# A change to a kernel

A Trainium2 kernel in raw Bass. Each change is traced through the code before it is run; then its result is given, and at the end why.

## The inputs

From the reference program:

~~~python
D_MODEL = 1024
BATCH = 1
SEQ = 256
DEPTH = 2
CHUNK = 64
N_A_LAYERS = DEPTH // 2
N_B_LAYERS = DEPTH - N_A_LAYERS
GMLP_BLOCK = 128
GMLP_WIDTH = D_MODEL
GMLP_GROUPS = 8
GMLP_GROUP_DIM = GMLP_WIDTH // GMLP_GROUPS
N_HEADS = 16
HEAD_DIM = D_MODEL // N_HEADS
LEFT_CHUNKS = 8
BAND = (LEFT_CHUNKS + 1) * CHUNK
PAD = LEFT_CHUNKS * CHUNK
REL_CLIP = 128
REL_SIZE = 2 * REL_CLIP + 1
D_FF = ((8 * D_MODEL // 3 + 127) // 128) * 128
CONV_WIDTH = 3
EPS = 1e-6
NEG_INF = -1e30
PLE_DIM = 256
SB_HEADS = 8
SB_HEAD_DIM = 64
SB_WIDTH = SB_HEADS * SB_HEAD_DIM
RW_HEADS = 8
RW_HEAD_DIM = 64
RW_WIDTH = RW_HEADS * RW_HEAD_DIM
RW_DECAY_LORA = 64
RW_AAA_LORA = 64
RW_GATE_LORA = 160
RW_GN_EPS = 64e-5
RW_IN = 3 * RW_WIDTH + RW_DECAY_LORA + RW_AAA_LORA + RW_GATE_LORA
HYB_IN = 3 * SB_WIDTH + RW_IN
HYB_OUT = SB_WIDTH + RW_WIDTH
MLA_HEADS = 16
MLA_NOPE = 64
MLA_ROPE = 32
MLA_V = 64
MLA_Q_RANK = 384
MLA_KV_RANK = 256
MLA_DOWN = MLA_Q_RANK + MLA_KV_RANK + MLA_ROPE
def setup_inputs(seed=0):
    out = dict(first_inputs(seed))
    for name, value in second_inputs(seed + 1).items():
        if name != "x":
            out[name + "_2"] = value
    return out
def setup_inputs(seed=0):
    import zlib
    import numpy as np
    out = dict(_drawn_inputs(seed))
    spreads = {}
    factors = {'a_v_norm_g': 5.007,
     'a_b_s': 7.592,
     'kv_norm_g': 8.0,
     'b_norm_g': 8.0,
     'f_conv_b': 5.26,
     'ffn_conv_b_2': 8.0,
     'ple_gate_norm_2': 5.866,
     'rw_a0_2': 4.227,
     'rw_k_k_2': 2.999,
     'rw_ln_w_2': 3.168,
     'rw_ln_b_2': 8.0,
     'mla_q_norm_2': 8.0,
     'mla_kv_norm_2': 5.198}
    for name, (base, spread) in spreads.items():
        noise = np.random.default_rng([zlib.crc32(name.encode()), seed]).standard_normal(out[name].shape)
        drawn = base * np.exp(spread * noise) if base else spread * noise
        out[name] = __import__('jax').numpy.asarray(drawn.astype(out[name].dtype))
    for name, factor in factors.items():
        out[name] = (out[name] * factor).astype(out[name].dtype)
    return out
~~~

## The kernel

This version passes the check below. Parts that the changes do not touch are left out, as marked.

~~~python
from contextlib import ExitStack
import numpy as np
import concourse.bass as bass
from concourse import mybir
F32 = mybir.dt.float32
F32R = mybir.dt.float32r
I32 = mybir.dt.int32
ALU = mybir.AluOpType
ACT = mybir.ActivationFunctionType
AX_X = mybir.AxisListType.X
P = 128
T = 256
D = 1024
KD = D // P
FF = 2816
KF = FF // P
PAIRS = KF // 2
CHUNK = 16 * P
RING = 4
AHEAD = 3
EPS = 1e-6
GN_EPS = 64e-5
NEG = -1e30
HCON = 6 * 128 + 6 * 64
HEADS = 16
RBLK = 4
RCH = 64
NRCH = T // RCH
MLA_SCALE = 96 ** -0.5
DECAY = -float(np.exp(np.float64(-0.5)))
_PLAN = [("gm_u", 2), ("gm_v", 4), ("gm_w", 2), ("gm_o", 4), ("up0", 22), ("dn0", 11),
         ("at_k", 4), ("at_q", 4), ("at_v", 4), ("at_o", 4), ("up1", 22), ("dn1", 11),
         ("hy", 14), ("hy_o", 4), ("up2", 22), ("dn2", 11), ("pl_p0", 1), ("pl_g0", 4),
         ("ml_d", 3), ("ml_k", 2), ("ml_v", 1), ("ml_q", 3), ("ml_o", 4),
         ("up3", 22), ("dn3", 11), ("pl_p1", 1), ("pl_g1", 4)]
C0, NCH = {}, 0
for _name, _n in _PLAN:
    C0[_name] = NCH
    NCH += _n
_VECS = [("a_norm", 8), ("a_vnorm", 8), ("kv_norm", 8), ("b_norm", 8), ("f_norm0", 8), ("f_norm1", 8),
         ("cw0", 132), ("cw1", 132), ("cb0", 44), ("cb1", 44), ("fin1", 8),
         ("at_norm0", 8), ("at_norm1", 8), ("ff_norm0", 8), ("ff_norm1", 8),
         ("cw2", 66), ("cw3", 66), ("cb2", 22), ("cb3", 22),
         ("pl_norm0", 8), ("pl_norm1", 8), ("pl_gnorm0", 8), ("pl_gnorm1", 8),
         ("rw_mu", 15), ("rw_a0", 4), ("rw_kk", 4), ("rw_ka", 4), ("rw_rk", 4), ("rw_lnw", 4), ("rw_lnb", 4),
         ("q_norm", 3), ("c_norm", 2), ("fin2", 8),
         ("eps", 1), ("gn_eps", 1), ("freq", 1), ("turn", 1), ("phase", 1), ("ln256", 1)]
VC, NV = {}, 0
# ... lines 49 to 66 stand in the diff
def source(c):
    if c < 2:
        return c + 4
    if c < 6:
        return c - 2
    if C0["at_q"] <= c < C0["at_q"] + 4:
        return c + 4
    if C0["at_v"] <= c < C0["at_v"] + 4:
        return c - 4
    if c in (C0["hy"] + 9, C0["hy"] + 10):
        return 2 * C0["hy"] + 19 - c
    if C0["ml_d"] <= c < C0["ml_d"] + 3:
        return C0["ml_d"] + (c - C0["ml_d"] + 1) % 3
    if C0["ml_k"] <= c < C0["ml_q"]:
        return c + 3
    if C0["ml_q"] <= c < C0["ml_o"]:
        return c - 3
    return c
LOOPED = ((2, C0["at_q"] // RING), ((C0["at_o"] + RING - 1) // RING, (C0["hy"] + 9) // RING),
          ((C0["hy"] + 10) // RING + 1, C0["ml_d"] // RING),
          ((C0["ml_o"] + RING - 1) // RING, NCH // RING), (NCH, NCH))
BY_ACT = (0, 1, 2, 8, 9, 11, 13, 12, 14, 15, 16, 17, 19, 20, 21)
BY_DVE = (3, 4, 5, 6, 7, 8, 10, 14, 16, 18)
EVACS = {4: 2}
MADE_AT = {12: 13, 13: 12, 10: 11, 11: 10}
def build(nc, stream, x_t, vecs, wst, bsp, rel, hyc, w0, lora, mlc, pos, p_t, out):
    with ExitStack() as ctx:
        def sem(name):
            return ctx.enter_context(nc.semaphore(name))
        def sb(name, shape, dt=F32, where=ctx):
            return where.enter_context(nc.sbuf_tensor(name, shape, dt))
        raw = [sb(f"raw{i}", [P, CHUNK]) for i in range(RING)]
        w_hi = [sb(f"w_hi{i}", [P, CHUNK], F32R) for i in range(RING)]
        sb("lo_offset", [P, 32])
        w_lo = [sb(f"w_lo{i}", [P, CHUNK], F32R) for i in range(RING)]
        hT = sb("hT", [P, KD, T])
        vec = sb("vec", [P, NV])
        eye_ones = sb("eye_ones", [P, 2 * P])
        rs = sb("rs", [P, T])
# ... lines 106 to 110 left out
        with ExitStack() as ph:
            xt = sb("xt", [P, KD, T], where=ph)
            xA = sb("xA", [P, KD, 2, T], F32R, ph)
# ... lines 114 to 153 left out
            stats, heads_out = (at_st, ml_st), (xA, xB)
# ... lines 155 to 180 left out
        ps = ctx.enter_context(nc.psum_tensor("ps", [P, 8, 512], F32))
        eye, ones = eye_ones[:, 0:P], eye_ones[:, P:2 * P]
        def half(bank, h):
            return ps[:, bank, T * h:T * h + T]
# ... lines 185 to 201 left out
        chunk_used = sem("chunk_used")
# ... lines 203 to 205 left out
        h_updated = sem("h_updated")
# ... lines 207 to 210 left out
        rs_made = sem("rs_made")
        gate_half, tail_sq = sem("gate_half"), sem("tail_sq")
# ... lines 213 to 217 left out
        raw_hi = sem("raw_hi")
        raw_lo = sem("raw_lo")
        raw_scaled = sem("raw_scaled")
# ... lines 221 to 228 left out
        down_bank = sem("down_bank")
# ... lines 230 to 276 left out
        def early_tile(n):
            return xB if n in (N_FF1, N_HY, N_ML) else xA
# ... lines 279 to 289 left out
        class Chunk:
            def __init__(self, first, it=None):
                self.first, self.it, self.slot = first, it, first % RING
            def count(self, more):
                return self.first + more if self.it is None else self.it * RING + (self.first + more)
            def landed(self):
                n = 16 * (self.first // RING + 1)
                return n if self.it is None else self.it * 16 + n
            def ahead(self):
                if self.it is None and self.first + AHEAD >= NCH:
                    return None
                return Chunk(self.first + AHEAD, self.it)
# ... lines 302 to 306 left out
        def wait_up(eng, g):
            if g in ends_chunk:
                eng.wait_ge(chunk_used, ends_chunk[g] + 1)
# ... lines 310 to 312 left out
        def _(sp):
# ... lines 314 to 341 left out
            for b in range(4):
                sp.wait_ge(xt_made, FINAL_XT + b + 1)
# ... lines 344 to 346 left out
        def _(pool):
# ... lines 348 to 361 left out
            pool.wait_ge(h_updated, 8)
# ... lines 363 to 377 left out
            pool.wait_ge(h_updated, 16)
            pool.dma_start(hcon[:], hyc[:, 2 * P:]).then_inc(hy_landed, 16)
            pool.dma_start(w0b, bass.AP(w0.tensor, 0, [[0, P], [1, 512]])).then_inc(hy_landed, 16)
            pool.wait_ge(x_lo_made, 5 * (OUT_HY + 1))
            pool.dma_start(lora_w[:], lora).then_inc(lora_landed, 16)
            add_squares(N_FF2)
            pool.wait_ge(h_updated, 20)
# ... lines 385 to 388 left out
            add_squares(N_PL0)
            add_squares(N_ML)
            add_squares(N_FF3)
            pool.wait_ge(h_updated, 32)
            pool.dma_start(pl_in[:], p_t[1]).then_inc(p_landed, 16)
            add_squares(N_PL1)
            add_squares(N_FIN2)
        @block.scalar
        def _(act):
            own = Own(act, act_own)
            def split_hi(c):
# ... lines 400 to 402 left out
                at_least(act, chunk_used, c.count(1 - RING))
# ... lines 404 to 413 left out
            def square(n, b, preload=True):
                if b == 0 and preload:
                    nc.scalar.preload_act_table_set("natural_log_exp_and_others")
                act.wait_ge(h_updated, 4 * (n - 1) + b + 1)
# ... lines 418 to 425 left out
            def root_norm(n):
                act.wait_ge(ss_summed, n + 1)
                inverse_root(rs[:], half(4, 0), D, rs_made)
# ... lines 429 to 432 left out
            def round_x(o, dst):
                for u in range(len(UNITS)):
                    round_unit(o, dst, u)
# ... lines 436 to 443 left out
            def ffn(f, n):
# ... lines 445 to 460 left out
                def pair(q, par, cu, cg, first=False, second=False):
# ... lines 462 to 467 left out
                    if both:
                        act.wait_ge(chunk_used, cu.count(1))
                        if first:
                            act.wait_ge(raw_scaled, SCALED_AT[n] + 1)
# ... lines 472 to 479 left out
                    act.wait_ge(chunk_used, cg.count(1))
                    if first:
                        act.wait_ge(raw_scaled, SCALED_AT[n] + 2)
# ... lines 483 to 508 left out
            def exponent(a, m):
                act.wait_ge(max_made, KD * a + m + 1)
                pr, st = probs[a][m % 3], stats[a]
                for i in range(2):
                    for t, (lo, hi) in enumerate(((0, P), (P, 384))):
# ... lines 514 to 558 left out
            def gelu(g):
                act.wait_ge(chunk_used, g + 1)
# ... lines 561 to 565 left out
                else:
                    act.wait_ge(raw_scaled, g + 1 if g < 2 else g - 3)
# ... lines 568 to 582 left out
            for u in range(4):
                round_unit(OUT_GATED, xB, u)
            gelu(7)
            round_unit(OUT_GATED, xB, 4)
            split_and_square("gm_o", N_FF0)
            round_x(OUT_FF0, xB)
# ... lines 589 to 593 left out
            round_x(OUT_KV, xB)
            early = EARLY[N_AT][1]
            for g in range(1, early):
                split_hi(Chunk(C0["at_k"] + g).ahead())
            def qkv_copy(g):
                act.wait_ge(chunk_used, C0["at_k"] + g + 1)
# ... lines 600 to 607 left out
            for g in range(5):
                if g >= early:
                    split_hi(Chunk(C0["at_k"] + g).ahead())
                else:
                    act.wait_ge(raw_scaled, SCALED_AT[N_AT] + g + 1)
                qkv_copy(g)
                if g == early - 1:
                    round_x(OUT_Q, xA)
# ... lines 616 to 655 left out
            round_x(OUT_FF1, xA)
# ... lines 657 to 667 left out
            inverse_root(rs[:], rs[:], 1, rs_made)
            split_hi(Chunk(c0 + 1).ahead())
            round_x(OUT_HY, xA)
# ... lines 671 to 690 left out
            def hy_copy(g):
                act.wait_ge(chunk_used, c0 + g + 1)
                if g < EARLY[N_HY][1]:
                    act.wait_ge(raw_scaled, SCALED_AT[N_HY] + g + 1)
# ... lines 695 to 782 left out
            for i, dst in ((8, 1), (9, 4), (11, 10), (13, 2), (12, 1), (14, 4), (15, 10), (16, 11), (17, 2), (19, 10),
                           (20, 7), (21, 1)):
                copy_product(i, dst)
            for b in range(2):
                act.wait_ge(g_proj, b + 1)
                nc.scalar.activation(slot[4][:, 2 * b:2 * b + 2, :],
                                     ps[:, 3, :].rearrange("p (b t) -> p b t", b=2), ACT.Copy).then_inc(g_out, 1)
            act.wait_ge(ch_y, 1)
            for b in range(2):
                nc.scalar.activation(slot[12][:, 2 * b:2 * b + 2, :],
                                     ps[:, 4 + b, :].rearrange("p (b t) -> p b t", b=2), ACT.Copy).then_inc(y_made, 1)
            for b in range(2):
                act.wait_ge(yc_made, b + 1)
                nc.scalar.activation(slot[13][:, 2 * b:2 * b + 2, :], slot[12][:, 2 * b:2 * b + 2, :],
                                     ACT.Square).then_inc(y_sq, 1)
            for b in range(2):
                act.wait_ge(y_var, b + 1)
                own.mark(nc.scalar.activation(slot[14][:, 2 * b:2 * b + 2, :],
                                              ps[:, b, :].rearrange("p (b t) -> p b t", b=2), ACT.Ln,
                                              bias=col("gn_eps")))
                own.wait()
                nc.scalar.activation(slot[14][:, 2 * b:2 * b + 2, :], slot[14][:, 2 * b:2 * b + 2, :], ACT.Exp,
                                     scale=-0.5).then_inc(y_rstd, 1)
            for b in range(2):
                act.wait_ge(ro_made, b + 1)
                nc.scalar.activation(xB[:, 4 + 2 * b:6 + 2 * b, 0, :], slot[15][:, 2 * b:2 * b + 2, :],
                                     ACT.Copy).then_inc(ro_hi, 1)
            co = C0["hy_o"]
            nc.scalar.preload_act_table_set("natural_log_exp_and_others")
            split_hi(Chunk(co + 1).ahead())
            square(N_FF2, 0, preload=False)
            split_hi(Chunk(co + 2).ahead())
            for b in range(1, 4):
                square(N_FF2, b)
            split_hi(Chunk(co + 3).ahead())
            split_hi(Chunk(co + 4).ahead())
            root_norm(N_FF2)
# ... lines 820 to 829 stand in the diff
                    else:
                        act.wait_ge(chunk_used, c0 + 1)
                    nc.scalar.activation(pl_sq[:, 2 * b:2 * b + 2, :], ps[:, b, :].rearrange("p (b t) -> p b t", b=2),
                                         ACT.Square).then_inc(e_evac, 1)
                split_hi(Chunk(c0).ahead())
                act.wait_ge(e_ss, i + 1)
                inverse_root(pl_rb[:], half(5, 1), D, e_rs)
                for g in range(4):
                    c = Chunk(c0 + 1 + g)
                    if g < 3:
# ... lines 840 to 852 stand in the diff
                                         ACT.Sigmoid).then_inc(g_on, 1)
                    if g == 3:
                        nc.scalar.preload_act_table_set("natural_log_exp_and_others")
                    for b in ((), (0,), (1,), (2, 3))[g]:
                        square(n + 1, b, preload=False)
                split_hi(c.ahead())
                root_norm(n + 1)
            ple(0)
            c0 = C0["ml_d"]
            def split_nope_hi(c):
                act.wait_ge(raw_landed[c.slot], c.landed())
                act.wait_ge(chunk_used, c.count(1 - RING))
                nc.scalar.activation(packed(w_hi[c.slot]), nope(raw[c.slot]), ACT.Copy).then_inc(hi_made, 1)
            def latent(s):
                act.wait_ge(raw_scaled, SCALED_AT[N_ML] + s + 1)
                b, n = ((2, 2), (4, 1), (0, 2))[s]
                two = ps[:, s, 0:n * T].rearrange("p (b t) -> p b t", b=n)
                nc.scalar.activation(xt[:, b:b + n, :], two, ACT.Square).then_inc(c_evac, 1)
                for k, h in ((((2, 0),), (), ((0, 0), (1, 1)))[s]):
                    nc.scalar.activation(xA[:, k, 0, :], half(s, h), ACT.Copy, scale=col("q_norm", k)).then_inc(lq_hi, 1)
                if s < 2:
                    nc.scalar.activation(xA[:, 3 + s, 0, :], half(s, 1 - s), ACT.Copy,
                                         scale=col("c_norm", s)).then_inc(kv_hi, 1)
            def latent_roots():
                act.wait_ge(c_ss, 2)
                own.mark(nc.scalar.activation(ml_tok[:, 0:2], ps[:, 4, 0:2], ACT.Ln, bias=col("eps"), scale=1.0 / 384))
                own.mark(nc.scalar.activation(ml_tok[:, 2:4], ps[:, 4, 2:4], ACT.Copy))
                own.wait()
                nc.scalar.activation(ml_tok[:, 0:2], ml_tok[:, 0:2], ACT.Exp, scale=-0.5).then_inc(c_rs, 1)
            def v_copy(i):
                wait_up(act, 8 + i)
                t, n = divmod(i, 2)
                nc.scalar.activation(ml_v[:, t, 512 * n:512 * n + 512], ps[:, V_BANK[i], :], ACT.Copy,
                                     scale=ml_tok[:, 2 + t:3 + t]).then_inc(ml_evac, 1)
            def q_copy(m):
                wait_up(act, 12 + m)
                for i in range(2):
# ... lines 890 to 945 left out
            split_and_square("ml_o", N_FF3)
            round_x(OUT_FF3, xB)
            ffn(3, N_FF3)
            ple(1)
        @block.vector
        def _(dve):
# ... lines 952 to 955 left out
            def split_lo(c):
                if c is None:
                    return
                dve.wait_ge(hi_made, c.count(1))
                nc.vector.tensor_tensor(w_lo[c.slot][:], raw[c.slot][:], w_hi[c.slot][:].bitcast(F32),
                                        ALU.subtract).then_inc(lo_made, 1)
            def root(n):
                dve.wait_ge(rs_made, n + 1)
# ... lines 964 to 995 left out
            def scale_x(o, dst, gain):
                for k in range(KD):
                    nc.vector.scalar_tensor_tensor(out=xt[:, k, :], in0=hT[:, k, :],
                                                   scalar=col(gain, k), in1=rs[:],
                                                   op0=ALU.mult, op1=ALU.mult).then_inc(xt_made, 1)
                    if k in rest_after:
                        rest_x(o, dst, rest_after[k])
                rest_x(o, dst, 4)
# ... lines 1004 to 1011 left out
            def scale_early(n, i, c, bank):
                dve.wait_ge(chunk_used, c + 1)
                two = ps[:, bank, :].rearrange("p (b t) -> p b t", b=2)
                nc.vector.tensor_tensor(two, two, rs[:].unsqueeze(1).broadcast_to([P, 2, T]),
                                        ALU.mult).then_inc(raw_scaled, 1)
            def add_quarter(b, bank):
                nc.vector.tensor_tensor(hT[:, 2 * b:2 * b + 2, :], hT[:, 2 * b:2 * b + 2, :],
                                        ps[:, bank, :].rearrange("p (b t) -> p b t", b=2),
                                        ALU.add).then_inc(h_updated, 1)
            def add_projection(name, n, banks=(4, 5, 6, 7)):
                for g in range(4):
                    split_lo(Chunk(C0[name] + g).ahead())
                    dve.wait_ge(chunk_used, C0[name] + g + 1)
# ... lines 1025 to 1030 left out
            def ffn(f, n):
# ... lines 1032 to 1049 left out
                def product(q, par):
# ... lines 1051 to 1054 left out
                    else:
                        up = ps[:, 2 * par, :].rearrange("p (b t) -> p b t", b=2)
                        if isinstance(q, int) and q == 0:
                            dve.wait_ge(raw_scaled, SCALED_AT[n] + 1)
# ... lines 1059 to 1065 left out
                def pair(q, par, cu, cg, first=False, second=False):
                    product_first = second and f == 2
                    if first:
                        for i in range(2):
                            scale_early(n, i, c0 + i, i)
# ... lines 1071 to 1107 left out
                for b in range(4):
                    if b < 3:
                        dve.wait_ge(down_bank, 3 * f + b + 1)
                    else:
                        dve.wait_ge(chunk_used, d0 + PAIRS)
# ... lines 1113 to 1127 left out
            def biased_max(a, m, bias, sign, by=None):
# ... lines 1129 to 1132 left out
                for i in range(2):
                    for t, (lo, hi) in enumerate(((0, P), (P, 384))):
# ... lines 1135 to 1144 left out
            def normalise(a, m):
# ... lines 1146 to 1148 left out
                for i in range(2):
                    for t, (lo, hi) in enumerate(((0, P), (P, 384))):
# ... lines 1151 to 1179 left out
            root(N_GM)
            for g in range(2):
                scale_early(N_GM, g, g, g)
# ... lines 1183 to 1199 left out
            scale_early(N_GM, 2, 6, 2)
            for k in range(KD):
                if k == 6:
                    scale_early(N_GM, 3, 7, 3)
# ... lines 1204 to 1216 left out
                if k in rest_after:
                    rest_x(OUT_GATED, xB, rest_after[k])
            rest_x(OUT_GATED, xB, 4)
            split_lo(Chunk(7).ahead())
            add_projection("gm_o", N_FF0)
            root(N_FF0)
            scale_x(OUT_FF0, xB, "f_norm0")
            ffn(0, N_FF0)
            root(N_AT)
            refine(rs[:], half(4, 0), D, at_pr[0][:, 0, 0:T])
            scale_x(OUT_KV, xB, "kv_norm")
            early = EARLY[N_AT][1]
            def at_max(m):
                biased_max(0, m, lambda i, t: at_bias[:, 2 * m + i, P * (1 - t):T], -1.0)
            scale_early(N_AT, 0, C0["at_k"], 0)
            scale_early(N_AT, 1, C0["at_k"] + 1, 1)
            split_lo(Chunk(C0["at_k"] + 1).ahead())
            scale_early(N_AT, 2, C0["at_k"] + 2, 2)
            dve.wait_ge(x_lo_made, 5 * OUT_Q)
            scale_x(OUT_Q, xA, "b_norm")
# ... lines 1237 to 1272 left out
            root(N_FF1)
            scale_x(OUT_FF1, xA, "f_norm1")
# ... lines 1275 to 1278 left out
            link(nc.vector.scalar_tensor_tensor(out=rs[:], in0=half(4, 1), scalar=1.0 / D, in1=fin_rs[:], op0=ALU.mult,
                                                op1=ALU.mult))
            nc.vector.tensor_tensor(rs[:], rs[:], fin_rs[:], ALU.mult).then_inc(fin_mean, 1)
            split_lo(Chunk(c0).ahead())
            nc.vector.tensor_scalar(om_mu[:], col("rw_mu", 0, 15), -1.0, 1.0, ALU.mult, ALU.add).then_inc(mu_ready, 1)
            root(N_HY)
            link(nc.vector.tensor_tensor(rs[:], rs[:], fin_rs[:], ALU.mult))
            scale_x(OUT_HY, xA, "at_norm0")
# ... lines 1287 to 1318 left out
            for g in range(3):
                scale_early(N_HY, g, c0 + g, g)
# ... lines 1321 to 1454 left out
            for b in range(2):
                dve.wait_ge(y_mean, b + 1)
                y = slot[12][:, 2 * b:2 * b + 2, :]
                nc.vector.tensor_tensor(y, y, ps[:, b, :].rearrange("p (b t) -> p b t", b=2), ALU.subtract).then_inc(yc_made, 1)
            dve.wait_ge(yc_made, 2)
            for k in range(RBLK):
                own.mark(nc.vector.scalar_tensor_tensor(out=slot[15][:, k, :], in0=slot[12][:, k, :],
                                                        scalar=col("rw_lnw", k), in1=slot[4][:, k, :], op0=ALU.mult,
                                                        op1=ALU.mult))
            dve.wait_ge(bonus_made, 6)
            for b in range(2):
                own.wait()
                dve.wait_ge(y_rstd, b + 1)
                y = slot[15][:, 2 * b:2 * b + 2, :]
                link(nc.vector.tensor_tensor(y, y, slot[14][:, 2 * b:2 * b + 2, :], ALU.mult))
                nc.vector.tensor_tensor(y, y, slot[9][:, 2 * b:2 * b + 2, :], ALU.add).then_inc(ro_made, 1)
            for b in range(2):
                dve.wait_ge(ro_hi, b + 1)
                nc.vector.tensor_tensor(xB[:, 4 + 2 * b:6 + 2 * b, 1, :], slot[15][:, 2 * b:2 * b + 2, :],
                                        xB[:, 4 + 2 * b:6 + 2 * b, 0, :].bitcast(F32), ALU.subtract).then_inc(ro_lo, 1)
            co = C0["hy_o"]
            for g in range(4):
                if g == 1 or g == 2:
                    split_lo(Chunk(co + g).ahead())
                dve.wait_ge(chunk_used, co + g + 1)
                if g == 0:
                    dve.wait_ge(fin_scaled, KD)
                add_quarter(g, 4 + g)
                if g:
                    rest_early(N_FF2, g - 1)
            rest_early(N_FF2, 3)
            fold_squares(N_FF2)
            split_lo(Chunk(co + 3).ahead())
            split_lo(Chunk(co + 4).ahead())
            root(N_FF2)
            scale_x(OUT_FF2, xB, "ff_norm0")
# ... lines 1491 to 1508 stand in the diff
                        own.wait()
                    added = nc.vector.tensor_tensor(pl_sq[:, to:to + 2, :], pl_sq[:, to:to + 2, :],
                                                    pl_sq[:, by:by + 2, :], ALU.add)
                    if by:
                        own.mark(added)
                added.then_inc(e_folded, 1)
                split_lo(Chunk(c0).ahead())
                dve.wait_ge(e_rs, i + 1)
                for k in range(KD):
                    own.mark(nc.vector.scalar_tensor_tensor(out=pl_e[:, k, :], in0=half(k // 2, k % 2),
# ... lines 1519 to 1531 stand in the diff
                                            ALU.add).then_inc(h_updated, 1)
                    if g == 1:
                        split_lo(Chunk(c0 + 3).ahead())
                    if i and g:
                        dve.wait_ge(h_updated, 4 * n + g + 1)
                        for k in (range(4), (4, 5))[g - 1]:
                            gained(k)
                    if n + 1 in EARLY and g:
                        rest_early(n + 1, g - 1)
                if n + 1 in EARLY:
                    rest_early(n + 1, 3)
                    fold_squares(n + 1)
                split_lo(c.ahead())
            ple(0)
            root(N_ML)
            c0 = C0["ml_d"]
            def split_nope_lo(c):
                dve.wait_ge(hi_made, c.count(1))
                nc.vector.tensor_tensor(packed(w_lo[c.slot]), nope(raw[c.slot]), packed(w_hi[c.slot]).bitcast(F32),
                                        ALU.subtract).then_inc(lo_made, 1)
            def rest_query(nth, k, s, h):
                dve.wait_ge(lq_hi, nth)
                nc.vector.scalar_tensor_tensor(out=xA[:, k, 1, :], in0=half(s, h), scalar=col("q_norm", k),
                                               in1=xA[:, k, 0, :].bitcast(F32), op0=ALU.mult,
                                               op1=ALU.subtract).then_inc(lq_lo, 1)
            def query_root():
                dve.wait_ge(c_rs, 2)
                y, tmp = ml_tok[:, 0:2], ml_tok[:, 4:6]
                link(nc.vector.tensor_tensor(tmp, y, y, ALU.mult))
                link(nc.vector.scalar_tensor_tensor(out=tmp, in0=ps[:, 4, 0:2], scalar=EPS * 384, in1=tmp, op0=ALU.add,
                                                    op1=ALU.mult))
                link(nc.vector.tensor_scalar(tmp, tmp, 0.5 / 384, -1.5, ALU.mult, ALU.add))
                link(nc.vector.tensor_tensor(y, y, tmp, ALU.mult))
            def k_scale(m):
                wait_up(dve, m)
                nc.vector.tensor_tensor(ml_k[:, m, :], half(K_BANK[m], 0), ml_rs[1], ALU.mult).then_inc(k_evac, 1)
# ... lines 1568 to 1577 left out
            scale_early(N_ML, 0, c0, 0)
            scale_early(N_ML, 1, c0 + 1, 1)
            for s in range(2):
                dve.wait_ge(kv_hi, s + 1)
                nc.vector.scalar_tensor_tensor(out=xA[:, 3 + s, 1, :], in0=half(s, 1 - s), scalar=col("c_norm", s),
                                               in1=xA[:, 3 + s, 0, :].bitcast(F32), op0=ALU.mult,
# ... lines 1584 to 1588 left out
            scale_early(N_ML, 2, c0 + 2, 2)
# ... lines 1590 to 1637 left out
            add_projection("ml_o", N_FF3, O_BANK)
            root(N_FF3)
            scale_x(OUT_FF3, xB, "ff_norm1")
            ffn(3, N_FF3)
            ple(1)
            own.wait()
            root(N_FIN2)
            for b in range(4):
                nc.vector.tensor_tensor(xt[:, 2 * b:2 * b + 2, :], pl_sq[:, 2 * b:2 * b + 2, :],
                                        rs[:].unsqueeze(1).broadcast_to([P, 2, T]), ALU.mult).then_inc(xt_made, 1)
        @block.tensor
        def _(pe):
# ... lines 1650 to 1679 left out
            def sum_folded(n):
                pe.wait_ge(sq_folded, FOLD_AT[n] + 1)
                plain(half(4, 0), ones, xt[:, 6, :], True, False)
                last = plain(half(4, 0), ones, xt[:, 7, :], False, True)
                if n == N_HY:
                    pe.wait_ge(fin_folded, 1)
                    plain(half(4, 1), ones, slot[2][:, 0, :], False, False)
                    last = plain(half(4, 1), ones, slot[2][:, 1, :], False, True)
                last.then_inc(ss_summed, 1)
            def wide_chunk(c, bank, x, ready=None, between={}, blocks=2):
                if c not in in_halves:
                    pe.wait_ge(lo_made, c.count(1))
                for k in range(KD):
                    if k in between:
                        between[k]()
                    if ready is not None:
                        ready(k, x_hi_made)
                        for part in range(2):
                            for b in range(blocks):
                                plain(half(bank, b), weight(c, 2 * k + b)[part], x[:, k, 0, :],
                                      k == 0 and b == 0 and part == 0, False)
                        ready(k, x_lo_made)
                        for b in range(blocks):
                            last = plain(half(bank, b), weight(c, 2 * k + b)[0], x[:, k, 1, :], False, k == KD - 1)
                        continue
                    for b in range(blocks):
                        last = three(half(bank, b), *weight(c, 2 * k + b), x[:, k, 0, :], x[:, k, 1, :],
                                     k == 0 and b == 0, k == KD - 1)
                last.then_inc(chunk_used, 1)
            def natural_chunk(c, bank, x, ready=None, between={}):
                pe.wait_ge(lo_made, c.count(1))
                for k in range(KD):
                    if k in between:
                        between[k]()
# ... lines 1714 to 1718 left out
                last.then_inc(chunk_used, 1)
            def x_ready(o):
                def ready(k, made):
                    for u, (lo, _) in enumerate(UNITS):
                        if lo == k:
                            pe.wait_ge(made, 5 * o + u + 1)
                return ready
            def early_ready(n):
                def ready(k, made):
                    if k % 2 == 0:
                        pe.wait_ge(raw_hi if made is x_hi_made else raw_lo, 4 * EARLY_AT[n] + k // 2 + 1)
                return ready
            def early_pair(n, ca, cb, at):
                x, ready = early_tile(n), early_ready(n)
                pe.wait_ge(lo_made, cb.count(1))
                for k in range(KD):
                    if k == at:
                        sum_folded(n)
                    ready(k, x_hi_made)
                    for bank, c in enumerate((ca, cb)):
# ... lines 1739 to 1743 left out
                    for bank, c in enumerate((ca, cb)):
                        for b in range(2):
                            last = plain(half(bank, b), weight(c, 2 * k + b)[0], x[:, k, 1, :], False, k == KD - 1)
                        if k == KD - 1:
                            last.then_inc(chunk_used, 1)
            def ffn(f, n, o, x=xB):
                c0, base, both = C0[f"up{f}"], PAIRS * f, f < 2
                up_used = up_conv if both else prod_made
                def pair(q, par, cu, cg, ready=None):
                    if ready is None:
                        pe.wait_ge(up_used, q + (base - 1))
                    wide_chunk(cu, 2 * par, x, ready)
                    if ready is None:
                        pe.wait_ge(gate_conv, q + (base - 1))
                    wide_chunk(cg, 2 * par + 1, x)
                def down(d, c, start=False, stop=False):
                    pe.wait_ge(lo_made, c.count(1))
# ... lines 1761 to 1771 left out
                    last.then_inc(chunk_used, 1)
                early_pair(n, Chunk(c0), Chunk(c0 + 1), 4)
                pair(1, 1, Chunk(c0 + 2), Chunk(c0 + 3), x_ready(o))
# ... lines 1775 to 1785 left out
            def project(name, x, ready):
                for g in range(4):
                    wide_chunk(Chunk(C0[name] + g), 4 + g, x, ready if g == 0 else None)
# ... lines 1789 to 1792 left out
            wide_chunk(in_halves[0], 0, xA, early_ready(N_GM), {4: lambda: pe.wait_ge(lo_made, 1)})
            pe.wait_ge(second_lo, 1)
            wide_chunk(in_halves[1], 1, xA, None, {4: lambda: pe.wait_ge(lo_made, 2)})
            def x_sums():
                pe.wait_ge(eye_landed, 16)
                sum_folded(N_GM)
# ... lines 1799 to 1810 left out
            natural_chunk(Chunk(2), 2, xA, None, {5: x_sums})
            natural_chunk(Chunk(3), 3, xA)
            pe.wait_ge(gm_evac, 1)
            natural_chunk(Chunk(4), 0, xA)
            pe.wait_ge(gm_evac, 2)
            natural_chunk(Chunk(5), 1, xA)
            pe.wait_ge(gm_evac, 3)
            wide_chunk(Chunk(6), 2, xA)
            pe.wait_ge(gm_evac, 4)
            wide_chunk(Chunk(7), 3, xA, None, {2: spatial_mix})
            pe.wait_ge(xt_made, 8 * OUT_GATED + 2)
            project("gm_o", xB, x_ready(OUT_GATED))
            ffn(0, N_FF0, OUT_FF0)
            def scores(m):
# ... lines 1825 to 1828 left out
                for i, r in enumerate(rows2):
                    plain(ps[:, 4 + i, 0:P], at_qT[r, m, 0:P], at_k[r, m, 0:P])
                for i, r in enumerate(rows2):
# ... lines 1832 to 1857 left out
            wide_chunk(Chunk(c0 + 2), 2, early_tile(N_AT))
            wide_chunk(Chunk(c0 + 3), 3, xB, x_ready(OUT_KV))
            pe.wait_ge(qkv_evac, 1)
            wide_chunk(Chunk(c0 + 4), 0, xA, x_ready(OUT_Q))
            pe.wait_ge(qkv_evac, 2)
            wide_chunk(Chunk(c0 + 5), 1, xA, None, {2: lambda: scores(0), 6: lambda: scores(1)})
            pe.wait_ge(qkv_evac, 5)
            wide_chunk(Chunk(c0 + 6), 0, xA, None, {4: lambda: turn(0, 0), 5: lambda: scores(2)})
            pe.wait_ge(qkv_evac, 6)
            wide_chunk(Chunk(c0 + 7), 1, xA, None, {2: lambda: turn(0, 1), 3: lambda: scores(3), 6: lambda: turn(0, 2)})
# ... lines 1868 to 1878 left out
            wide_chunk(Chunk(C0["at_o"]), 4, xA, ready_o, {2: lambda: mixes(6, 7)})
            for g in range(1, 4):
                wide_chunk(Chunk(C0["at_o"] + g), 4 + g, xA)
            ffn(1, N_FF1, OUT_FF1, xA)
# ... lines 1883 to 1935 left out
            for g in range(14):
                if g == 4:
                    pe.wait_ge(rs_made, N_HY + 1)
# ... lines 1939 to 1948 left out
                elif g < EARLY[N_HY][1]:
                    wide_chunk(Chunk(c0 + g), hy_bank(g), early_tile(N_HY))
                elif g >= 12:
                    natural_chunk(Chunk(c0 + g), hy_bank(g), xA, None, stick_in[g])
                else:
                    wide_chunk(Chunk(c0 + g), hy_bank(g), xA, x_ready(OUT_HY) if g == EARLY[N_HY][1] else None,
# ... lines 1955 to 2060 left out
            for c in range(NRCH):
# ... lines 2062 to 2066 left out
                elif c:
                    if c == 2:
                        pe.wait_ge(lo_made, co[3].count(1))
# ... lines 2070 to 2081 left out
                if c < NRCH - 1:
                    for p, s, hf in each():
                        plain(ps[s, 2, 64 * p:64 * p + 64], tile(3, hf, p, c), u(p, s), stop=False)
                        last = plain(ps[s, 2, 64 * p:64 * p + 64], tile(5, hf, p, c), tile(6, hf, p, c), start=False)
                    last.then_inc(ch_s, 1)
                for p, s, hf in each():
                    out = ps[s, 4 + p // 2, T * (p % 2) + RCH * c:T * (p % 2) + RCH * c + RCH]
                    if c:
                        plain(out, state((c - 1) % 2, p, s), tile(0, hf, p, c), stop=False)
                    plain(out, u(p, s), tile(13, hf, p, c), start=c == 0, stop=False)
                    last = plain(out, tile(6, hf, p, c), tile(14, hf, p, c), start=False)
            last.then_inc(ch_y, 1)
            out_rows(3, 0)
            out_rows(3, 1)
            head_sums(0, 12, h_mean, y_mean, lambda b: pe.wait_ge(y_made, b // 2 + 1) if b % 2 == 0 else None)
            out_rows(3, 2)
            out_rows(3, 3)
            out_rows(0, 0)
            head_sums(0, 13, h_mean, y_var, lambda b: pe.wait_ge(y_sq, b // 2 + 1) if b % 2 == 0 else None)
            for k in range(1, 4):
                out_rows(0, k)
            for k in range(4):
                out_rows(1, k)
            for g in range(4):
                for k in range(4, KD):
                    if g == 0 and k % 2 == 0:
                        pe.wait_ge(ro_lo, k // 2 - 1)
                    last = out_rows(g, k)
                last.then_inc(chunk_used, 1)
            ffn(2, N_FF2, OUT_FF2)
            def last_gate(n, c):
                pe.wait_ge(lo_made, c.count(1))
                pe.wait_ge(h_updated, 4 * n + 1)
                for b, out in enumerate((half(5, 0), half(1, 0))):
                    for k in range(KD):
                        if b and k == 5:
                            square_sums(n + 1, (0, 2))
# ... lines 2119 to 2131 stand in the diff
                    if b % 2 and b < KD - 1:
                        last.then_inc(e_done, 1)
                last.then_inc(chunk_used, 1)
                def e_sums():
                    pe.wait_ge(e_folded, i + 1)
# ... lines 2137 to 2149 stand in the diff
                plain(half(5, 0), ones, xt[:, 3, :], True, False)
                plain(half(5, 0), ones, xt[:, 4, :], False, True).then_inc(c_ss, 1)
            def token_sums():
                pe.wait_ge(k_evac, 1)
                for t in range(2):
                    plain(ps[:, 4, 2 + t:3 + t], ml_rs[1][:, P * t:P * t + P], eye[:, 0:1], t == 0, True)
                for t in range(2):
                    for k in range(3):
                        last = plain(ps[:, 4, t:t + 1], xt[:, k, P * t:P * t + P], ones[:, 0:1], False, k == 2)
                last.then_inc(c_ss, 1)
            c0 = C0["ml_d"]
            early_pair(N_ML, Chunk(c0), Chunk(c0 + 1), 5)
            wide_chunk(Chunk(c0 + 2), 2, early_tile(N_ML), None, {5: latent_sums})
            for m in range(KD):
                c = Chunk(C0["ml_k"] + m // 4)
                if m % 4 == 0:
                    pe.wait_ge(lo_made, c.count(1))
                if m == 0:
                    pe.wait_ge(kv_lo, 2)
                elif m == 1:
                    pe.wait_ge(kr_made, 1)
                elif m == 2:
                    pe.wait_ge(lq_lo, 1)
                    plain(half(6, 0), ml_fold[64:128, :], ml_kr[64:128, :]).then_inc(fold_done, 1)
                elif m == 4:
                    pe.wait_ge(lq_lo, 3)
                elif m >= 5:
                    pe.wait_ge(k_evac, m - 4)
                if m == 5:
                    pe.wait_ge(c_evac, 3)
                    token_sums()
                for k in range(2):
                    last = three(half(K_BANK[m], 0), *weight(c, 4 * k + m % 4), xA[:, 3 + k, 0, :], xA[:, 3 + k, 1, :], k == 0, k == 1)
                last.then_inc(chunk_used if m % 4 == 3 else up_done, 1)
            c = Chunk(C0["ml_v"])
            pe.wait_ge(lo_made, c.count(1))
            for i in range(4):
                t, n = divmod(i, 2)
                pe.wait_ge(k_evac, 4 + i)
                for k in range(2):
                    last = three_natural(ps[:, V_BANK[i], :], xA[:, 3 + k, 0, P * t:P * t + P], xA[:, 3 + k, 1, P * t:P * t + P],
                                         *weight(c, KD * k + 4 * n, 4), k == 0, k == 1)
                last.then_inc(chunk_used if i == 3 else up_done, 1)
            def q_pair(m):
# ... lines 2194 to 2200 left out
                for i in range(6 * m, 6 * m + 6):
                    (h, k), c = divmod(i, 3), Chunk(C0["ml_q"] + i // 16)
                    if i % 16 == 0:
                        pe.wait_ge(lo_made, c.count(1))
                    last = three(half(m % 2, h % 2), *weight(c, i % 16), xA[:, k, 0, :], xA[:, k, 1, :],
                                 k == 0 and h % 2 == 0, k == 2)
                    if i % 16 == 15:
                        last.then_inc(chunk_used, 1)
                if m < 7:
                    last.then_inc(up_done, 1)
            def ml_scores(m):
# ... lines 2212 to 2218 left out
                for (qlo, qhi), (lo, hi), keys in (((0, P), (0, P), P), ((P, T), (P, 384), T)):
                    for i, r in enumerate(rows2):
                        plain(ps[:, 4 + i, lo:hi], ml_q[r, m, qlo:qhi], ml_k[r, m, 0:keys], lo == 0, False)
                    for i, r in enumerate(rows2):
# ... lines 2223 to 2256 left out
            pe.wait_ge(lo_made, Chunk(C0["ml_o"]).count(1))
# ... lines 2258 to 2263 left out
            pe.wait_ge(lo_made, Chunk(C0["ml_o"] + 1).count(1))
# ... lines 2265 to 2277 left out
            for k in (6, 7):
                for g in range(2):
                    last = o_rows(g, (k,))
                    if k == 7:
                        last.then_inc(chunk_used, 1)
            for g in range(2, 4):
                wide_chunk(Chunk(C0["ml_o"] + g), O_BANK[g], xB)
            ffn(3, N_FF3, OUT_FF3)
# ... lines 2286 to 2308 left out
    after = (i[:, None] > i[None, :])
# ... lines 2310 to 2323 left out
def kernel(**inputs):
# ... lines 2325 to 2360 left out
    vecs = {
# ... lines 2362 to 2364 left out
        "at_norm0": a["attn_norm_2"][0], "at_norm1": a["attn_norm_2"][1], "ff_norm0": a["ffn_norm_2"][0],
        "ff_norm1": a["ffn_norm_2"][1], "cw2": a["ffn_conv_w_2"][0], "cw3": a["ffn_conv_w_2"][1],
        "cb2": a["ffn_conv_b_2"][0], "cb3": a["ffn_conv_b_2"][1], "pl_norm0": a["ple_norm_2"][0],
        "pl_norm1": a["ple_norm_2"][1], "pl_gnorm0": a["ple_gate_norm_2"][0], "pl_gnorm1": a["ple_gate_norm_2"][1],
# ... lines 2369 to 2401 left out
~~~

## The check

Each version is built for the chip and then run in the instruction-level simulator with its race detector on. The run must end, and the outputs must be finite and agree with the reference within bounds. A version can fail by a data race, a semaphore race, a deadlock, NaN or inf, wrong values, a read of memory that it has not written, or a refusal by the build. The simulator fills memory that was never written with NaN and refuses most reads of bytes that still belong to an earlier tile.

## Change 1, to the kernel above

~~~diff
--- before.py
+++ after.py
@@ -49,18 +49,19 @@
 for _name, _n in _VECS:
     VC[_name] = NV
     NV += _n
-OUT_GATED, OUT_FF0, OUT_KV, OUT_Q, OUT_FF1, OUT_HY, OUT_FF2, OUT_PL0, OUT_FF3, OUT_PL1 = range(10)
+OUT_GATED, OUT_FF0, OUT_KV, OUT_Q, OUT_FF1, OUT_HY, OUT_FF2, OUT_FF3 = range(8)
 N_GM, N_FF0, N_AT, N_FF1, N_HY, N_FF2, N_PL0, N_ML, N_FF3, N_PL1, N_FIN2 = range(11)
 EARLY = {N_GM: ("a_norm", 4), N_FF0: ("f_norm0", 2), N_AT: ("kv_norm", 3), N_FF1: ("f_norm1", 2), N_HY: ("at_norm0", 3),
-         N_FF2: ("ff_norm0", 2), N_ML: ("at_norm1", 3), N_FF3: ("ff_norm1", 2)}
+         N_FF2: ("ff_norm0", 2), N_PL0: ("pl_gnorm0", 4), N_ML: ("at_norm1", 3), N_FF3: ("ff_norm1", 2),
+         N_PL1: ("pl_gnorm1", 5)}
 EARLY_AT = {n: i for i, n in enumerate(EARLY)}
 SCALED_AT = {n: sum(c for m, (_, c) in EARLY.items() if m < n) for n in EARLY}
 FOLDED = tuple(range(N_FIN2))
 POOLED = {n: 2 if n in FOLDED else 1 for n in range(11)}
 ADDED_BY = {n: sum(POOLED[m] for m in range(n)) for n in range(11)}
 FOLD_AT = {n: i for i, n in enumerate(FOLDED)}
-FINAL_XT = 8 * 10
-GATE_BANK = (4, 6, 7, 5)
+FINAL_XT = 8 * 8
+GATE_BANK = (6, 7, 4, 5)
 K_BANK, V_BANK, O_BANK = (3, 7, 0, 1, 2, 3, 7, 0), (1, 2, 3, 7), (0, 1, 6, 7)
 UNITS = ((0, 1), (1, 2), (2, 4), (4, 6), (6, 8))
 BESIDE = 8
@@ -820,10 +821,9 @@
             round_x(OUT_FF2, xB)
             ffn(2, N_FF2)
             def ple(i):
-                n, o = (N_PL0, OUT_PL0) if i == 0 else (N_PL1, OUT_PL1)
+                n = N_PL1 if i else N_PL0
                 c0 = C0[f"pl_p{i}"]
                 square_norm(n)
-                round_x(o, xA)
                 for b in range(4):
                     if b < 3:
                         act.wait_ge(e_done, 3 * i + b + 1)
@@ -840,13 +840,13 @@
                         split_hi(c.ahead())
                     elif i:
                         square(n + 1, 2, preload=False)
-                        act.wait_ge(gate_half, 1)
+                        act.wait_ge(raw_scaled, SCALED_AT[n] + 4)
                         nc.scalar.activation(pl_sg[1][:, 0, :], half(5, 0), ACT.Sigmoid).then_inc(g_on, 1)
-                        act.wait_ge(chunk_used, c.count(1))
+                        act.wait_ge(raw_scaled, SCALED_AT[n] + 5)
                         nc.scalar.activation(pl_sg[1][:, 1, :], half(1, 0), ACT.Sigmoid).then_inc(g_on, 1)
                         nc.scalar.preload_act_table_set("natural_log_exp_and_others")
                         break
-                    act.wait_ge(chunk_used, c.count(1))
+                    act.wait_ge(raw_scaled, SCALED_AT[n] + g + 1)
                     if g >= 2:
                         act.wait_ge(h_updated, 4 * n + g - 1)
                     nc.scalar.activation(pl_sg[g % 2][:], ps[:, GATE_BANK[g], :].rearrange("p (b t) -> p b t", b=2),
@@ -1491,18 +1491,21 @@
             ffn(2, N_FF2)
             def gained(k):
                 own.mark(nc.vector.tensor_scalar(pl_sq[:, k, :], hT[:, k, :], col("fin2", k), None, ALU.mult))
-            def gate_tail(n):
-                for b in range(2):
+            def gate_tail(n, c):
+                for b, out in enumerate((half(5, 0), half(1, 0))):
+                    if b:
+                        dve.wait_ge(chunk_used, c.count(1))
+                    else:
+                        dve.wait_ge(gate_half, 1)
+                    nc.vector.tensor_tensor(out, out, rs[:], ALU.mult).then_inc(raw_scaled, 1)
                     dve.wait_ge(g_on, 8 + b)
                     link(nc.vector.tensor_tensor(pl_sg[1][:, b, :], pl_sg[1][:, b, :], pl_e[:, 6 + b, :], ALU.mult))
                     link(nc.vector.tensor_tensor(hT[:, 6 + b, :], hT[:, 6 + b, :], pl_sg[1][:, b, :], ALU.add))
                     nc.vector.tensor_tensor(xt[:, 6 + b, :], hT[:, 6 + b, :], hT[:, 6 + b, :], ALU.mult).then_inc(tail_sq, 1)
                     gained(6 + b)
             def ple(i):
-                n, o = (N_PL0, OUT_PL0) if i == 0 else (N_PL1, OUT_PL1)
+                n = N_PL1 if i else N_PL0
                 c0 = C0[f"pl_p{i}"]
-                root(n)
-                scale_x(o, xA, f"pl_gnorm{i}")
                 for evacs, to, by in ((2, 0, 2), (4, 4, 6), (4, 4, 0)):
                     dve.wait_ge(e_evac, 4 * i + evacs)
                     if by == 0:
@@ -1519,13 +1522,15 @@
                                                             scalar=col(f"pl_norm{i}", k), in1=pl_rb[:], op0=ALU.mult,
                                                             op1=ALU.mult))
                 own.wait()
+                root(n)
                 for g in range(4):
                     c = Chunk(c0 + 1 + g)
                     if g < 2:
                         split_lo(c.ahead())
                     if i and g == 3:
-                        gate_tail(n)
+                        gate_tail(n, c)
                         break
+                    scale_early(n, g, c0 + 1 + g, GATE_BANK[g])
                     dve.wait_ge(g_on, 4 * i + g + 1)
                     link(nc.vector.tensor_tensor(pl_sg[g % 2][:], pl_sg[g % 2][:], pl_e[:, 2 * g:2 * g + 2, :], ALU.mult))
                     nc.vector.tensor_tensor(hT[:, 2 * g:2 * g + 2, :], hT[:, 2 * g:2 * g + 2, :], pl_sg[g % 2][:],
@@ -2119,13 +2124,11 @@
                         last = three(out, *weight(c, 2 * k + b), xA[:, k, 0, :], xA[:, k, 1, :], k == 0, k == KD - 1)
                     last.then_inc(chunk_used if b else gate_half, 1)
             def ple(i):
-                n, o = (N_PL0, OUT_PL0) if i == 0 else (N_PL1, OUT_PL1)
+                n = N_PL1 if i else N_PL0
                 c = Chunk(C0[f"pl_p{i}"])
                 pe.wait_ge(p_lo, i + 1)
                 pe.wait_ge(lo_made, c.count(1))
                 for b in range(KD):
-                    if b == 4:
-                        sum_folded(n)
                     for k in range(2):
                         last = three(half(b // 2, b % 2), *weight(c, KD * k + b), pl_x[:, k, 0, :], pl_x[:, k, 1, :],
                                      k == 0, k == 1)
@@ -2137,13 +2140,15 @@
                     plain(half(5, 1), ones, pl_sq[:, 4, :], True, False)
                     plain(half(5, 1), ones, pl_sq[:, 5, :], False, True).then_inc(e_ss, 1)
                 for g in range(4):
+                    if g == 2:
+                        pe.wait_ge(rs_made, n + 1)
                     if g == 3:
                         pe.wait_ge(e_rs, i + 1)
                         if i:
                             last_gate(n, Chunk(C0["pl_g1"] + 3))
                             break
-                    early = {3: e_sums} if g == 1 else {}
-                    wide_chunk(Chunk(C0[f"pl_g{i}"] + g), GATE_BANK[g], xA, x_ready(o) if g == 0 else None, early)
+                    between = ({3: lambda: sum_folded(n)}, {3: e_sums}, {}, {})[g]
+                    wide_chunk(Chunk(C0[f"pl_g{i}"] + g), GATE_BANK[g], xA, early_ready(n) if g == 0 else None, between)
             ple(0)
             def latent_sums():
                 pe.wait_ge(c_evac, 2)
~~~

### Trace

1. Hunks in order.
   - Constants: `OUT_PL0` and `OUT_PL1` go, `OUT_FF3` becomes 7, and `FINAL_XT` becomes 64. `EARLY` gains N_PL0 (4) and N_PL1 (5). `GATE_BANK` becomes (6, 7, 4, 5).
   - ACT `ple`: `round_x` goes. Sigmoids wait on `raw_scaled`.
   - DVE `gate_tail`: scales half(5,0) and half(1,0) in place.
   - DVE `ple`: `scale_x` goes, `root(n)` moves after `pl_e`, and `scale_early` is added per gate.
   - PE `ple`: `sum_folded(n)` moves from the P chunk (b == 4) to gate 0, k = 3. Gate 0 uses `early_ready(n)`, and gate 2 waits for `rs_made`.

2. Do the output counters agree? Eight outputs remain, each giving eight `xt_made` increments, so the final writes start at 64 = `FINAL_XT`. FF3 waits for 5*7+u+1 and follows seven outputs. Both uses agree.

3. Do the `raw_scaled` totals agree? SCALED_AT: GM 0, FF0 4, AT 6, FF1 9, HY 11, FF2 14, PL0 16, ML 20, FF3 23, PL1 25.
   - ple(0) scales g = 0..3, which takes the count 16 to 20, and ACT waits 17..20.
   - ML then starts from 20.
   - ple(1) scales g = 0, 1, 2, reaching 28, then two in the tail, reaching 30. ACT waits 26, 27, 28, then 29 and 30.
   - Only DVE increments in the printed lines, in order. This closes.

4. Who writes xA for the early path? `early_tile` gives xA for N_PL0 and N_PL1. EARLY_AT is 6 and 9, so gate 0 waits `raw_hi` at 25..28 (PL0) and 37..40 (PL1). The producers inside `ffn` and `square` are left out. The printed callers in `ple` use the form `if n + 1 in EARLY`, and `rest_early`/`fold_squares` take n, so the dictionary entry plausibly turns them on. After their first two up chunks, ffn(2) and ffn(3) read x from xB, as ffn(0) does before N_AT's early xA. N_ML's early tile is xB, apart from the gates' xA.

5. Can the moved `sum_folded` deadlock?
   - ACT `square_norm(n)` waits `ss_summed`, which PE gives in gate 0 at k = 3. Gate 0 needs the lo of chunk c0+1.
   - `ple` itself first splits c0+3, so c0..c0+2 come from the end of ffn, before `square_norm`.
   - PE finishes P without a wait on its evacuation, since banks 0..3 are distinct. Gate 1 needs chunk c0+2 and, at k = 3, `e_folded`. ACT evacuates after `square_norm`, DVE folds, and `e_sums` runs.
   - `e_rs` then releases DVE. Its `root(n)` needs the ACT write issued earlier. Gate 2 waits for `rs_made`, already available, and gate 3 for `e_rs`.
   - The ACT splits of c0+4 and c0+5 precede the `raw_scaled` waits. No cycle is found.

6. Bank 4. `sum_folded(n)` writes half(4,0), ACT's inverse root reads it, and gate 2 writes bank 4 after `rs_made` n+1. That wait closes the read. The body of `inverse_root` is left out.
   In ple(1), does `square_sums(n + 1, (0, 2))` inside `last_gate` hit bank 4 while gate 2's output is live? The old guard, `h_updated` at 4n+1, covered gate 0's use of bank 4 and does not cover gate 2's. ACT issues `square(n+1, 1)` after the sigmoid of g = 2, and that queue is strict FIFO. A sum needing the second pair of squares comes after the read. The body is left out, so this is probable rather than shown.

7. Bank 5. `e_sums` writes half(5,1) in gate 1 and ACT reads it before `e_rs`. Gate 3 or `last_gate` waits `e_rs`. DVE scales half(5,0) after `gate_half`, when PE has moved to half(1,0), a different bank. The scale of half(1,0) waits `chunk_used`. The E value in bank 1 was read into `pl_e` before `h_updated` 4n+1, on which `last_gate` waits. This holds.

8. Legality and lifetimes. The in-place multiply has one PSUM input and one SBUF input (`rs`), fp32 out, which is legal on VectorE. `rs` is rewritten by `root_norm(n+1)` only after sums that depend on all four h quarters, so after every scale. ACT's xt squares of n+1 are issued after `square_norm(n)` waited for `ss_summed`, and DVE's squares of quarter 3 in `gate_tail` come after `root(n)`. Both are ordered.

9. Banks 6 and 7 at entry. The up projections use banks 0..3 (2*par, 2*par+1), and `ple` writes 0..3 straight after ffn with no wait on the adds. So the down sums sit in banks 4..7, four quarters added by DVE behind `down_bank` 3f+b+1 and, for b = 3, `chunk_used`. `add_projection` uses `banks=(4, 5, 6, 7)` by quarter as its default. What keeps gate 0, now in bank 6, from writing before DVE has added quarter 2?
   - Old code: `sum_folded(n)` at b == 4 of the P chunk waited for `sq_folded`, which needs every quarter. Then gate 0 waited for `x_ready`. Gates came after all the adds.
   - New code, ple(0): PE waits `p_lo`, `lo_made` c0+1, runs P, waits `lo_made` c0+2, then `early_ready` at k = 0, `raw_hi` ≥ 25. That value needs only h quarter 0 (`h_updated` 21).
   - The first matmul then writes half(6,0) with k == 0, b == 0, part == 0 as the starting flag.

10. Could another wait cover it? The `raw_lo` wait comes after those writes. By the hy_o pattern (`rest_early(…, g - 1)` after `add_quarter(g)`) quarter 0's lo follows only the add of quarter 1. `sum_folded` comes at k = 3, too late. The lo of chunk c0+1 needs only d0+8 used, so it can be split before the adds. In hy_o the corresponding split stands before the quarter-2 add. `p_lo` rests on data fetched around `h_updated` 20, before ffn(2)'s adds. The DVE lines at the end of ffn are left out, so the place of the split is not proved.

11. Gate 1 in bank 7: gate 0 has by then waited `raw_lo` for quarter 3, after all adds, so bank 7 is covered. Bank 6 alone is exposed. On time alone the P chunk's 48 matmuls probably outlast the two remaining adds, so values would likely survive, yet the pair has no semaphore edge. The Trainium skill's PSUM page asks for a semaphore guard by bank and quadrant between TensorE writes and VectorE reads.

12. Weighing. Counters, wait cycles and most bank reuse close. The strongest fault is gate 0's write to bank 6 against DVE's read of the ffn's third down bank, once the `sq_folded` wait left the P chunk. It rests on the bank map and split order in omitted lines. The forecast is that the race detector reports it in ple(0); if the omitted lines order it, the version should pass.

Verdict before the run: it fails with a data race (chance of passing: 46 in 100).

### Result

The version failed with a data race.

~~~text
PsumBankConflict: PSUM bank conflict (core 0): PE WRITE(ps) and the earlier DVE READ(ps) both use PSUM bank 6, partitions 0-31, and nothing orders them: the earlier instruction is DVE instruction #906 and engine PE is only synchronized with DVE instructions through #902.
Prior Instruction I-4172 : DVE TensorTensor wait:S[down_bank]>=9 out=[dt.float32@hT_set+1024:[[2048, 128], [1, 512]]] in=[dt.float32@hT_set+1024:[[2048, 128], [1, 512]], dt.float32@ps_set+3072:[[4096, 128], [1, 512]]] op=AluOpType.add  update:S[h_updated]++1
Current Instruction I-11747 :  PE Matmult wait:S[raw_hi]>=25 out=[dt.float32@ps_set+3072:[[4096, 128], [1, 256]]] in=[dt.float32r@xA_set:[[4096, 128], [1, 256]], dt.float32r@w_hi2_set:[[2048, 128], [1, 128]]] start_tensor_calc=True stop_tensor_calc=False tile_size=(128, 128) tile_position=(0, 0) 
~~~

## Trying a fix

Step 9 found this: I-11747 is gate 0 with `raw_hi` 25, I-4172 the quarter-2 add behind `down_bank` 9. Gate 0 needs `h_updated` at `4 * n - 1`. The `GATE_BANK` move likewise leaves step 6's bank 4 unguarded in print; `4 * n + 3` before `square_sums` orders it.

~~~diff
--- before.py
+++ after.py
@@ -2121,4 +2121,5 @@
                     for k in range(KD):
                         if b and k == 5:
+                            pe.wait_ge(h_updated, 4 * n + 3)
                             square_sums(n + 1, (0, 2))
                         last = three(out, *weight(c, 2 * k + b), xA[:, k, 0, :], xA[:, k, 1, :], k == 0, k == KD - 1)
@@ -2143,4 +2144,6 @@
                     if g == 2:
                         pe.wait_ge(rs_made, n + 1)
+                    if g == 0:
+                        pe.wait_ge(h_updated, 4 * n - 1)
                     if g == 3:
                         pe.wait_ge(e_rs, i + 1)
~~~

Counts 23 and 35 are the quarter-2 adds before ple(0) and ple(1), so bank 6 is read before gate 0 writes it. Count 39 follows the sigmoid of gate 2. Neither awaited add needs a later matmul, so no cycle appears in the printed lines. The remaining risk is another bank or tile reuse in left-out lines that the first error hid; a pass is more likely than not. Chance of passing: 77 in 100.

The patched version passed the check.

The run confirms the bank 6 edge; the patched version was not run on a chip. The wait at `4 * n - 1` cures the fault and gives up gate 0's start before the quarter-2 add. "`4 * n + 3` before `square_sums` orders it" rests on a left-out body, guessed to write bank 4. That hunk may be more order than needed.

## Why change 1 failed

The deciding rule, from the message and the Trainium skill's PSUM page, is that accesses by two engines to one bank and quadrant must be ordered by semaphores, directly or through a chain of waits.

In the kernel before the change, `if b == 4: sum_folded(n)` and gate 0's `x_ready(o)` both stood behind all four adds, so the adds had read banks 4 to 7 before gate 0's first write. Of the waits that follow an add, the change left only the one for quarter 0's hi part before that write. `GATE_BANK` also moved gate 0 from bank 4, which the quarter-0 add reads, to bank 6, which the quarter-2 add reads.

On a chip, an overlap raises `PSUM_COLLISION`, and an early write destroys the sum. How often the timing allows it was not run; the intervening P chunk makes it unlikely.

The trace in hindsight. Steps 9 and 10 decided it. Step 5 is false in "The ACT splits of c0+4 and c0+5 precede the `raw_scaled` waits": the c0+5 split is issued at g = 1, after the g = 0 wait for `raw_scaled` `SCALED_AT[n] + 1`; its finding of no cycle stands. Step 10 left open where the `lo_made` split falls; the result settles that no such wait covered the read. Steps 4, 6 and 10 rested on left-out lines. Step 6's doubt about bank 4 in `last_gate` is not settled by the run, since the patched version puts a wait there.

To carry over. When a PE wait such as `sum_folded` is moved later or PSUM banks are reassigned, list every earlier access by another engine, read or write, to each bank that the matmuls write. Check that a wait before the first write, not one midway through the chunk, covers the last of them on each engine.
